# A change to a kernel

A Trainium2 kernel in raw Bass. Each change is traced through the code before it is run; then its result is given, and at the end why.

## The inputs

From the reference program:

~~~python
D_MODEL = 1024
BATCH = 1
SEQ = 512
DEPTH = 2
HEAD_DIM = 64
PLE_DIM = 256
GRID_W = 64
ROPE_THETA = 10000.0
RMS_EPS = 1e-6
D_FF = 2816
A_HEADS = 12
A_KV_HEADS = 4
A_GROUP = A_HEADS // A_KV_HEADS
A_RADIUS = 128
B_PAIRS = ((128, 1), (512, 4), (2048, 16))
B_SLOTS = 4
B_HEADS = B_SLOTS * len(B_PAIRS)
C_HEADS = D_MODEL // HEAD_DIM
NA_KH = 8
NA_KW = 16
A_Q = A_HEADS * HEAD_DIM
A_KV = A_KV_HEADS * HEAD_DIM
B_W = B_HEADS * HEAD_DIM
AB_IN = A_Q + 2 * A_KV + 3 * B_W
AB_OUT = A_Q + B_SLOTS * HEAD_DIM
C_IN = 3 * C_HEADS * HEAD_DIM
C_OUT = C_HEADS * HEAD_DIM
N_EVEN = (DEPTH + 1) // 2
N_ODD = DEPTH // 2
NEG_INF = -1e30
DEPTH_2 = 1
EPS = 1e-6
D_MIX = D_MODEL
HG_HEADS = 4
HG_DK = 128
HG_DV = 128
HG_WIDTH = HG_HEADS * HG_DV
HG_CHUNK = 64
NSA_HEADS = 8
NSA_KV_GROUPS = 2
NSA_HD = 64
NSA_WIDTH = NSA_HEADS * NSA_HD
NSA_KV = NSA_KV_GROUPS * NSA_HD
CMP_BLOCK = 32
CMP_STRIDE = 16
CMP_HIDDEN = 256
SEL_BLOCK = 64
N_SEL = 16
WINDOW = 512
Q_BLOCK = 128
TOP_K = 8
def setup_inputs(seed=0):
    out = dict(first_inputs(seed))
    for name, value in second_inputs(seed + 1).items():
        if name != "x":
            out[name + "_2"] = value
    return out
def setup_inputs(seed=0):
    import zlib
    import numpy as np
    out = dict(_drawn_inputs(seed))
    spreads = {}
    factors = {'sink_a': 56.32,
     'norm1_g_2': 2.969,
     'hg_norm_g_2': 16.467,
     'cmp_pos_k_2': 8.0,
     'cmp_b1_k_2': 60.97,
     'cmp_pos_v_2': 14.085,
     'cmp_b1_v_2': 64.0,
     'final_g_2': 7.93,
     'norm2_g_2': 4.7,
     'router_bias_2': 3.366}
    for name, (base, spread) in spreads.items():
        noise = np.random.default_rng([zlib.crc32(name.encode()), seed]).standard_normal(out[name].shape)
        drawn = base * np.exp(spread * noise) if base else spread * noise
        out[name] = __import__('jax').numpy.asarray(drawn.astype(out[name].dtype))
    for name, factor in factors.items():
        out[name] = (out[name] * factor).astype(out[name].dtype)
    return out
~~~

## The kernel

This version passes the check below. Parts that the changes do not touch are left out, as marked.

~~~python
from contextlib import ExitStack, contextmanager
import numpy as np
import concourse.bass as bass
from concourse import mybir
ALU = mybir.AluOpType
ACT = mybir.ActivationFunctionType
AX = mybir.AxisListType
F32 = mybir.dt.float32
F32R = mybir.dt.float32r
I32 = mybir.dt.int32
P = 128
T = 512
TT = T // P
D = 1024
KD = D // P
# ... lines 16 to 24 left out
TOP_K = 8
MAX_BLOCKS = T * TOP_K // P + N_EXP
MIN_BLOCKS = T * TOP_K // P
# ... lines 28 to 79 left out
        self.eng, self.sem, self.n, self.turn = eng, sem, 0, None
# ... lines 81 to 96 left out
def block_kernel(nc, dr, out, stop_at=None):
    with ExitStack() as ctx:
        def sb(name, n):
            return ctx.enter_context(nc.sbuf_tensor(name, [P, n], F32))
        def sem(name):
            return ctx.enter_context(nc.semaphore(name))
# ... lines 103 to 131 left out
        ps_t = ctx.enter_context(nc.psum_tensor("ps", [P, 8 * T], F32))
# ... lines 133 to 139 left out
        ps = tiles(ps_t[:, :], T)
# ... lines 141 to 209 left out
        def plan_ab():
            q, kk = tiles(big[:, 0:12 * T], T), tiles(big[:, 12 * T:20 * T], T)
            v = tiles(big[:, 20 * T:20 * T + 4 * D], D)
            units = []
            rows = [slice(64 * hf, 64 * hf + 64) for hf in range(2)]
            for p in range(6):
                for t in range(TT):
                    lo, hi = max(t - 1, 0), min(t + 2, TT)
                    n, a, b = (hi - lo) * P, (lo - t + 1) * P, 2 * (len(units) % 2)
                    units.append(dict(
                        mms=[(b + hf, 0, n, q[rows[hf], p, t * P:t * P + P], kk[rows[hf], p // 3, lo * P:hi * P])
# ... lines 221 to 226 left out
            for p in range(2):
                for t in range(TT):
                    tk = slice(t * P, t * P + P)
                    c0 = [[256 + (4 * g + 2 * p + hf) * HD for g in range(3)] for hf in range(2)]
                    units.append(dict(
                        mms=[(hf, 0, T, q[rows[hf], 6 + p, tk], kk[rows[hf], 2 + p, :]) for hf in range(2)]
                        + [(2 + hf, 0, P, q[rows[hf], 8 + p, tk], kk[rows[hf], 4 + p, tk]) for hf in range(2)]
                        + [(2 + hf, P, P, q[rows[hf], 10 + p, tk], kk[rows[hf], 6 + p, tk]) for hf in range(2)],
# ... lines 235 to 242 left out
        def plan_c():
            q, kk = tiles(big[:, 0:8 * T], T), tiles(big[:, 8 * T:16 * T], T)
            v = tiles(big[:, 16 * T:16 * T + 8 * D], D)
            units = []
            for p in range(8):
                for t in range(TT):
                    lo, b = C_LO[t], 2 * (len(units) % 2)
                    slot = len(units) // 2 % 3
                    units.append(dict(
                        mms=[(b + hf, 0, 256, q[64 * hf:64 * hf + 64, p, t * P:t * P + P], kk[64 * hf:64 * hf + 64, p, lo:lo + 256])
                             for hf in range(2)],
                        masks=[[(b + hf, 0, 256, mask[:, D * slot + T * (t % 2) + 256 * hf:D * slot + T * (t % 2) + 256 * hf + 256], 0)]
# ... lines 255 to 271 left out
        def plan_n():
# ... lines 273 to 275 left out
            rows = [slice(64 * hf, 64 * hf + 64) for hf in range(2)]
            units = []
            for p in range(4):
                for t in range(TT):
                    n, tk = (t + 1) * P, slice(t * P, t * P + P)
                    units.append(dict(
                        mms=[(2 * g + hf, n, qr[rows[hf], p, tk], kk[rows[hf], g, 0:n]) for g in range(2) for hf in range(2)],
# ... lines 283 to 285 left out
                        cmp=[(hf, q[rows[hf], p, tk], kcmp[rows[hf], :], (p * TT + t) * 32) for hf in range(2)]))
# ... lines 287 to 327 left out
        s_part = [xn_buf[:, 0:1536], xn_buf[:, 1536:3072], s_buf[:, 0:1536]]
        pt_part = [pt_buf[:, 0:1536], s_buf[:, 1536:3072]]
        v_shifted = sem("v_shifted")
        def scores_of(name, j, hf):
            a = 768 * hf if name == "ab" else 768 * hf + 256 * (j // 3 % 2)
            return s_part[j % 3][:, a:a + (768 if name == "ab" else 256)]
        def turned_of(name, j):
            return pt_part[j % 2] if name == "ab" else pt_part[j % 2][:, T * (j // 2 % 2):T * (j // 2 % 2) + T]
        S_SLOTS, PT_SLOTS = {"ab": 3, "c": 6}, {"ab": 2, "c": 4}
        negm_p, den_p, rden_p = ([small[:, a + 8 * j:a + 8 * j + 8] for j in range(2)] for a in (128, 144, 168))
        es_p, nsink = small[:, 160:168], small[:, 184:196]
        r_sb = acc[:, :]
        c_bias_in = [sem(f"c_bias_in{s}") for s in range(3)]
        p_in, p_upper, p_step = sem("p_in"), sem("p_upper"), sem("p_step")
        hg = {n: sem(f"hg_{n}") for n in ("mask_in", "sig", "ln", "diff", "e", "ql", "kl", "qk", "mul", "pv",
                                          "ex", "kx", "x_ps", "x_sb", "o_sq", "o_sum", "o_std", "o_out", "lbe")}
        cm = {n: sem(f"cm_{n}") for n in ("blk", "step")}
        rt = {n: sem(f"rt_{n}") for n in ("lg_sig",)}
        moe = {n: sem(f"moe_{n}") for n in ("sil_hid", "dn", "sh")}
        tab = {n: sem(f"tab_{n}") for n in (
            "const_in",
            "xt_ps", "xt_sb",
            "diag",
            "tok_ps", "tok_sb", "tok_out",
            "sel_rank",
            "pairs",
            "filled",
            "in",
            "scaled",
            "blocks", "ready")}
        gathered = [sem(f"gathered{s}") for s in range(2)]
        raw_in = [[sem(f"raw_in{s}{j}") for j in range(3)] for s in range(2)]
        raw_upper = [sem(f"raw_upper{j}") for j in range(3)]
        raw_parted = [sem(f"raw_parted{j}") for j in range(3)]
        bk = {n: sem(f"bk_{n}") for n in (
            "staged", "asked",
            "tx", "xh", "xt",
            "gua", "gu",
            "sil", "hid",
            "ht", "hth", "hts",
            "dn",
            "oev")}
# ... lines 370 to 376 stand in the diff
               [h_buf[:, 0:RAW], h_buf[:, RAW:2 * RAW], s_buf[:, RAW:2 * RAW]]]
        raw_hi = [hid_buf[:, 2 * j * RAW:(2 * j + 1) * RAW] for j in range(3)]
        raw_lo = [hid_buf[:, (2 * j + 1) * RAW:(2 * j + 2) * RAW] for j in range(3)]
        xg = [sq_buf[:, :], tmp_buf[:, :]]
        xgt_hi, xgt_lo = ([tiles(b[:, s * D:(s + 1) * D], P) for s in range(2)] for b in (w_hi_buf, w_lo_buf))
        o_sb = [stage_buf[:, s * D:(s + 1) * D] for s in range(2)]
        ht_at = 16384 + NS * SCMAX
        hid_t_hi, hid_t_lo = ([tiles(hid_buf[:, ht_at + (2 * j + s) * EXP_H:ht_at + (2 * j + s + 1) * EXP_H], P)
                               for s in range(2)] for j in range(2))
        tok = big[:, 12288:16384].rearrange("p (t n) -> p t n", n=D)
        x_tok, sh_tok = (b[:, :].rearrange("p (t n) -> p t n", n=D) for b in (mixed_buf, xn_buf))
        diag = tiles(pt_buf[:, 0:2 * D], P)
        g2_row, fin_row = rot[:, 0:D], [std[:, :], rstd[:, :]]
        rows = ([big[:, 12288 + r * D:12288 + (r + 1) * D] for r in range(4)] +
                [h_buf[:, r * D:(r + 1) * D] for r in range(4)] + [big[:, r * D:(r + 1) * D] for r in range(4, 12)])
        last_hi, last_lo = raw_hi[0], raw_lo[0]
        LATE = [(0, 4), (0, 5), (0, 6), (1, 4), (1, 5), (1, 6), (0, 7), (1, 7)] + [(t, k) for t in (2, 3) for k in range(4, 8)]
        late_row = {tk: rows[i] for i, tk in enumerate(LATE)}
        sil_b, hid_b = ([sil_buf[:, (2 * j + s) * EXP_H:(2 * j + s + 1) * EXP_H] for s in range(2)] for j in range(2))
        slot_r, slot_b, slot_w = (pt_buf[:, 1920 + 32 * j:1952 + 32 * j] for j in range(3))
        slot_f, slot_i = small[:, 0:32], small[:, 32:64].bitcast(I32)
        ssq, sdev, sinv = small[:, 64:68], small[:, 68:72], small[:, 72:76]
        before, iota_t = mask[:, 0:P], mask[:, P:P + T]
        iota_e2 = mask[:, 640:704]
        slot_no, tok_no = mask[:, 704:705], mask[:, 705:709]
        BLOCKS, NO_ROW = MAX_BLOCKS + 4, 4096
        tab_f, FAR = mask[:, 1024:1024 + BLOCKS], 16384
# ... lines 404 to 410 stand in the diff
        def u(phase):
            return BASE[phase][0]
        hg_b = [rstd[:, :]] + [xn_buf[:, (4 + hd) * T:(5 + hd) * T] for hd in range(1, 4)]
        hg_e = [tmp[:, 0, :], tmp[:, 1, :], s_buf[:, 5 * T:6 * T], s_buf[:, 6 * T:7 * T]]
        hg_kl, hg_ql = ([s_buf[:, (j + s) * T:(j + s + 1) * T] for s in range(2)] for j in (0, 2))
        cm_blk = [[mask[:, 1792 + l * 62:1792 + (l + 1) * 62] for l in range(16)],
                  [(acc if l < 8 else sq_buf)[:, (l // 8) * T + l % 8 * 62:(l // 8) * T + (l % 8 + 1) * 62] for l in range(16)]]
        cm_tok, cm_x, cm_t = mask[0:62, 1792:1792 + T], pt_buf[:, 5 * T:5 * T + 248], acc[:, 0:248]
        hg_masked = [tiles(b[:, 4 * T:5 * T], P) for b in (s_buf, pt_buf)]
        X_PAIRS = [(a, b) for a in range(TT) for b in range(a + 1, TT)]
        STAGES = ["ffn1_0", "mix_0", "ffn2_0", "ple_0", "ffn1_1", "mix_1", "ffn2_1", "ple_1", "mix_2", "moe"]
        if stop_at is not None:
            STAGES = STAGES[:STAGES.index(stop_at) + 1]
        ORDER = [ph for st in STAGES for ph in STAGE_PHASES[st]]
        def each_unit(eng, phase, part, work=None, lead=None, beside=0, hook=None):
            n = BASE[phase][1]
            step = 6 if phase.startswith("down") else 2
            then = ORDER[ORDER.index(phase) + 1:][:1]
            ahead = bool(then) and then[0] not in WHOLE
            def floats(j):
                return DOWN[j % 3] * P if phase.startswith("down") else UNIT
            def turn(i, last):
                for j in range(step):
                    if lead is not None and isinstance(i, int) and j == 1:
                        lead()
                    if not last or j + 2 < step:
                        part(phase, i, step, j + 2, floats((j + 2) % step))
                    if work is not None:
                        work(i, j)
            turns = n // step if ahead else n // step - 1
            if beside:
                with eng.Fori(0, beside) as i:
                    turn(i, False)
                work = None
                for i in range(beside, turns):
                    turn(i, False)
            elif hook is not None:
                for i in range(turns):
                    turn(i, False)
                    if i == 0:
                        hook()
            elif lead is not None:
# ... lines 453 to 463 left out
        def _(sp):
# ... lines 465 to 513 left out
            for st in STAGES:
# ... lines 515 to 531 left out
                elif st == "mix_1":
                    def bias(n):
                        sp.dma_start(mask[:, n % 3 * D:(n % 3 + 1) * D], dr["rpb"][n, :, :]).then_inc(c_bias_in[n % 3], 16)
# ... lines 535 to 543 left out
                    vs = tiles(big[:, 16 * T:16 * T + 8 * D], D)
# ... lines 545 to 617 left out
            if stop_at is None:
                for t in range(TT):
                    sp.wait_ge(fin["y"], t + 1)
                    sp.dma_start(out[t * P:(t + 1) * P, :], x_tok[:, t, :]).then_inc(out_done, 16)
# ... lines 622 to 627 left out
        def _(pe):
# ... lines 629 to 1066 left out
            def fill_table():
                for t in range(TT):
                    pe.wait_ge(tab["pairs"], t + 1)
                    pe.wait_ge(tab["scaled"], t + 1)
                    for k in range(TOP_K):
                        last = nc.tensor.matmul(ps[:, 6, 0:BLOCKS], at_r[t][:, k, :], at_b[t][:, k, :],
                                                start=(t == 0 and k == 0), stop=(t == TT - 1 and k == TOP_K - 1))
# ... lines 1074 to 1091 left out
            def turn_tokens(s, n, landed):
# ... lines 1093 to 1095 left out
                for k in range(KD):
                    last = nc.tensor.transpose(ps[:, k // 4, (k % 4) * P:(k % 4) * P + P], xg[s][:, k * P:k * P + P], eye[:, :])
# ... lines 1098 to 1107 left out
                    last.then_inc(bk["gua" if j == 0 else "gu"], 1)
            def turn_hidden(s, n):
                pe.wait_ge(bk["hid"], n + 1)
                for j in range(2):
                    last = nc.tensor.transpose(ps[:, 3, j * P:j * P + P], hid_b[s][:, j * P:j * P + P], eye[:, :])
                last.then_inc(bk["ht"], 1)
            def routed():
                pe.wait_ge(tab["ready"], 1)
                more_n = pe.value_load(n_more[0:1, 0:1], min_val=MIN_BLOCKS // 2 - 2, max_val=MAX_BLOCKS // 2 - 2)
                pe.sem_inc(bk["dn"], 1)
                pe.sem_inc(bk["oev"], 2)
                shared_between(range(4))
                turn_tokens(0, None, 16)
                shared_between(range(4, 6))
                turn_tokens(1, 1, 16)
                shared_between(range(6, KD))
                gate_up(0, 0)
                pe.wait_ge(moe["sh"], KD)
                turn_hidden(0, 0)
                def down(s, i, last=False):
                    pe.wait_ge(bk["hts"], i * 2 + (s + 1))
                    pe.wait_ge(raw_parted[2], i * 2 + (s + 1))
                    pe.wait_ge(bk["oev"], i * 2 + (s + 1))
                    wh, wl = (tiles(last_hi, D), tiles(last_lo, D)) if last else (tiles(raw_hi[2], D), tiles(raw_lo[2], D))
                    for n in range(2):
                        for j in range(2):
                            c = slice(n * T, (n + 1) * T)
                            done = three(ps[:, 4 + 2 * s + n, :], hid_t_hi[s][:, j, :], hid_t_lo[s][:, j, :],
                                         wh[:, j, c], wl[:, j, c], j == 0, j == 1)
                    done.then_inc(bk["dn"], 1)
                with pe.Fori(0, more_n + 1) as i:
                    for s in range(2):
                        turn_tokens(s, i * 2 + (s + 2), i * 16 + 32)
                        gate_up(1 - s, i * 2 + (s + 1))
                        down(s, i)
                        turn_hidden(1 - s, i * 2 + (s + 1))
                gate_up(1, more_n * 2 + 3)
                down(0, more_n + 1)
                turn_hidden(1, more_n * 2 + 3)
                down(1, more_n + 1, last=True)
                pe.wait_ge(bk["oev"], more_n * 2 + 6)
            def sum_rows():
# ... lines 1150 to 1160 stand in the diff
                    s = j % 2
                    pe.wait_ge(loaded[s], 16 * ((U + j) // 2 + 1))
                    w = tiles(stage[s], P)
                    for k in range(KD):
                        last = nc.tensor.matmul(ps[:, j, :], w[:, k, :], xn[:, k, :], start=(k == 0), stop=(k == KD - 1))
                    last.then_inc(units_done, 1)
            for st in STAGES:
                if st.startswith("ffn"):
                    ffn(st)
                elif st.startswith("ple"):
                    l = st[-1]
                    dense(f"pg_{l}", st)
                    pe.wait_ge(p_step, int(l) * 7 + 1)
                    U = u(f"pp_{l}")
                    pe.wait_ge(evac_done, U + 2)
                    for s in range(2):
                        pe.wait_ge(parted, CUT[f"pp_{l}"] + s + 1)
                        wh, wl = tiles(w_hi[s], T), tiles(w_lo[s], T)
                        for m in range(4):
                            for k in range(2):
                                c, t = slice(m * P, m * P + P), slice(k * T, k * T + T)
                                last = three(ps[:, 4 * s + m, :], wh[:, k, c], wl[:, k, c], p_hi[:, t], p_lo[:, t],
                                             k == 0, k == 1)
                            last.then_inc(units_done if m == 3 else p_step, 1)
                elif st == "mix_0":
                    pe.wait_ge(consts_in, 48)
                    dense("in_ab", st)
                    spread_rstd(st)
                    token_major("v_ab")
                    folded("ab")
                    dense("out_ab", "out_ab")
                elif st == "mix_1":
                    dense("in_c", st)
                    spread_rstd(st)
                    token_major("v_c")
                    folded("c")
                    dense("out_c", "out_c")
                elif st == "mix_2":
                    pe.wait_ge(evac_done, u("in_2") + 1)
                    norm_sum("norm1")
                    spread_factor("norm1")
                    dense("in_2", "norm1")
# ... lines 1203 to 1225 left out
        def _(act):
# ... lines 1227 to 1273 left out
            def norm(name, part=True, shift=None):
# ... lines 1275 to 1281 left out
                nc.scalar.activation(o, a, ACT.Sqrt, bias=eps_2 if name == "norm1" else eps[:, 0:1], scale=1.0 / D).then_inc(std_ready, 1)
# ... lines 1283 to 1357 left out
            def gated():
                units = n_units
                def evacuate(k, o):
                    act.wait_ge(att["pt_ready"], k + 1)
                    nc.scalar.activation(o, ps[:, 4 + k % 2, :], ACT.Copy).then_inc(att["pts"], 1)
                for i in range(len(units) + 2):
                    if i >= 2:
# ... lines 1365 to 1367 left out
                        for m, k in enumerate(units[j]["pieces"]):
                            evacuate(k, n_pt[j % 2][:, m * T:m * T + T])
                        if j == C_AT:
                            for hf in range(2):
                                evacuate(c_pieces[hf], c_pt[:, T * hf:T * hf + T])
# ... lines 1373 to 1436 left out
            for st in STAGES:
# ... lines 1438 to 1501 left out
                elif st == "moe":
                    def h_tokens(t):
                        act.wait_ge(tab["xt_ps"], t + 1)
                        b = 2 + 2 * (t % 2)
                        nc.scalar.activation(x_tok[:, t, :], ps_t[:, b * T:b * T + D], ACT.Copy).then_inc(tab["xt_sb"], 1)
# ... lines 1507 to 1517 left out
                    nc.scalar.activation(g2_row, ps_t[:, 0:D], ACT.Copy).then_inc(tab["tok_sb"], 1)
# ... lines 1519 to 1524 left out
                    for t in range(TT):
                        act.wait_ge(tab["tok_ps"], 2 + t + 1)
                        nc.scalar.activation(tok[:, t, :], ps_t[:, 2 * (t % 2) * T:2 * (t % 2) * T + D], ACT.Copy
# ... lines 1528 to 1536 left out
                    def shared_out(m):
                        act.wait_ge(moe["dn"], m + 1)
                        j, t = m // TT, m % TT
                        nc.scalar.activation(sh_tok[:, t, j * T:(j + 1) * T], ps[:, 4 + m % 4, :], ACT.Copy).then_inc(moe["sh"], 1)
# ... lines 1541 to 1545 left out
                    def tokens(s, n):
                        act.wait_ge(bk["tx"], n)
                        nc.scalar.activation(xgt_hi[s], tiles(ps_t[:, 0:D], P), ACT.Copy).then_inc(bk["xh"], 1)
                    def silu(s, n):
                        act.wait_ge(bk["gu"], n)
                        nc.scalar.activation(sil_b[s], ps[:, 2, 0:EXP_H], ACT.Silu).then_inc(bk["sil"], 1)
                    for m in range(KD):
                        shared_out(m)
                        if m == 1:
                            raw_part(0, 0, 16)
                        elif m == 3:
                            tokens(0, 1)
                            raw_part(0, 1, 16)
                        elif m == 5:
                            tokens(1, 2)
                    act.wait_ge(tab["blocks"], 1)
                    more_n = act.value_load(n_more[0:1, 0:1], min_val=MIN_BLOCKS // 2 - 2, max_val=MAX_BLOCKS // 2 - 2)
                    for s in range(2):
                        act.sem_inc(o_out[s], 16)
                    raw_part(1, 0, 16, (bk["gua"], 1))
                    silu(0, 1)
                    raw_part(1, 1, 16, (bk["gu"], 1))
                    def hidden_high(s, i):
                        act.wait_ge(bk["ht"], i * 2 + (s + 1))
                        nc.scalar.activation(hid_t_hi[s], tiles(ps[:, 3, 0:EXP_H], P), ACT.Copy).then_inc(bk["hth"], 1)
                    def evacuate(s, i):
                        act.wait_ge(bk["dn"], i * 2 + (s + 2))
                        act.wait_ge(o_out[s], i * 16 + 16)
                        b = 4 + 2 * s
                        nc.scalar.activation(o_sb[s], ps_t[:, b * T:b * T + D], ACT.Copy).then_inc(bk["oev"], 1)
                    with act.Fori(0, more_n + 1) as i:
                        for s in range(2):
                            hidden_high(s, i)
                            tokens(s, i * 2 + (s + 3))
                            raw_part(s, 2, i * 16 + 16, (bk["dn"], i * 2 + (s + 1)))
                            raw_part(s, 0, i * 16 + 32, (bk["gua"], i * 2 + (s + 2)))
                            silu(1 - s, i * 2 + (s + 2))
                            raw_part(s, 1, i * 16 + 32, (bk["gu"], i * 2 + (s + 2)))
                            evacuate(s, i)
                    hidden_high(0, more_n + 1)
                    raw_part(0, 2, more_n * 16 + 32, (bk["dn"], more_n * 2 + 3))
                    act.wait_ge(raw_in[1][2], more_n * 16 + 32)
                    act.wait_ge(bk["gua"], more_n * 2 + 4)
                    nc.scalar.activation(last_hi, raw[1][2], ACT.Copy).then_inc(raw_upper[2], 1)
# ... lines 1590 to 1601 stand in the diff
                        nc.scalar.activation(sdev[:, t:t + 1], ssq[:, t:t + 1], ACT.Sqrt, bias=eps[:, 0:1], scale=1.0 / D
                                             ).then_inc(fin["std"], 1)
        @block.gpsimd
        def _(pool):
            link = Chain(pool, pool_own)
            link(nc.gpsimd.memset(ones[:, :], 1.0))
            link(nc.gpsimd.memset(eps_2, EPS * EPS))
            nc.gpsimd.memset(eps[:, :], EPS).then_inc(set_up, 1)
            def lower(phase, turn, step, j, n=UNIT):
                s = j % 2
                pool.wait_ge(upper_done, turn * step + (CUT[phase] + j + 1))
                nc.gpsimd.tensor_tensor(w_lo[s][:, 0:n], stage[s][:, 0:n], w_hi[s][:, 0:n].bitcast(F32), ALU.subtract
                                        ).then_inc(parted, 1)
            def weights(phase):
                each_unit(pool, phase, lower)
            def hgrn():
                q, kk = tiles(big[:, R_HQ:R_HF], T), tiles(big[:, R_HF:R_HG], T)
                for i in range(28):
                    hd, lv = i // 7, i % 7
                    n = 8 * hd + lv
                    pool.wait_ge(hg["e"], i + 1)
                    if n >= 2:
                        pool.wait_ge(hg["qk"], n - 1)
                    half = 64 >> lv
                    o, a, b = (x.rearrange("p (n c) -> p n c", c=2 * half)[:, :, 0:half] for x in (hg_kl[n % 2], kk[:, hd, :], hg_e[i % 4]))
                    nc.gpsimd.tensor_tensor(o, a, b, ALU.mult).then_inc(hg["kl"], 1)
            for j in range(2):
                lower(ORDER[0], 0, 2, j)
            for st in STAGES:
                if st == "mix_1":
                    weights("in_c")
                    weights("v_c")
                    weights("out_c")
                elif st == "mix_2":
                    weights("in_2")
                    weights("tok_2")
                    hgrn()
                    for j in range(2):
                        lower("out_2", 0, 2, j)
                    weights("out_2")
                elif st != "moe":
                    if st == "mix_0":
# ... lines 1644 to 1646 left out
                else:
# ... lines 1648 to 1652 left out
                    for s in range(2):
                        link(nc.gpsimd.memset(xg[s], 0.0))
                    pool.wait_ge(tab["in"], 2)
                    more_n = pool.value_load(n_more[0:1, 0:1], min_val=MIN_BLOCKS // 2 - 2, max_val=MAX_BLOCKS // 2 - 2)
                    pool.wait_ge(tab["tok_out"], 16)
                    def gather(s, b, n):
                        nc.gpsimd.tensor_copy(idx[:, s:s + 1], tab_f[:, b]).then_inc(bk["staged"], 1)
                        pool.wait_ge(bk["staged"], n)
                        pool.sem_inc(bk["asked"], 1)
                        nc.gpsimd.indirect_dma_start(
                            out=xg[s], out_offset=None, in_=dr["tok"],
                            in_offset=bass.IndirectOffsetOnAxis(ap=idx[:, s:s + 1], axis=0),
                            bounds_check=T - 1, oob_is_err=False).then_inc(gathered[s], 16)
                    for s in range(2):
                        gather(s, slice(s, s + 1), s + 1)
                    pool.wait_ge(bk["tx"], 1)
                    gather(0, slice(2, 3), 3)
                    with pool.Fori(0, more_n) as i:
                        for s in range(2):
                            pool.wait_ge(bk["tx"], i * 2 + (s + 2))
                            gather(1 - s, bass.ds(i * 2 + (s + 3), 1), i * 2 + (s + 4))
                    pool.wait_ge(bk["tx"], more_n * 2 + 2)
                    gather(1, bass.ds(more_n * 2 + 3, 1), more_n * 2 + 4)
                    def fetch(row, t, k, done):
                        pool.sem_inc(bk["asked"], 1)
                        n = t * TOP_K + k
                        nc.gpsimd.indirect_dma_start(
                            out=row.bitcast(I32), out_offset=None, in_=dr["slots"].rearrange("b p n -> (b p) n"),
                            in_offset=bass.IndirectOffsetOnAxis(ap=slot_i[:, n:n + 1], axis=0)).then_inc(done, 16)
                    for s in range(2):
                        pool.wait_ge(o_out[s], more_n * 16)
                    for k in range(EARLY):
                        if k == 2:
                            pool.wait_ge(o_out[0], more_n * 16 + 16)
                            pool.wait_ge(bk["gu"], more_n * 2 + 4)
                        elif k == 3:
                            pool.wait_ge(o_out[1], more_n * 16 + 16)
                            pool.wait_ge(bk["dn"], more_n * 2 + 4)
                        for t in range(TT):
                            if k < 2 and t % 2 == 0:
                                pool.wait_ge(raw_parted[t // 2], more_n * 2 + (3 + k))
                            fetch(rows[k * TT + t], t, k, row_in[k])
                    for i, (t, k) in enumerate(LATE):
                        if i == 0:
                            for s in range(2):
                                pool.wait_ge(o_out[s], more_n * 16 + 32)
                            pool.wait_ge(o_out[0], more_n * 16 + 48)
# ... lines 1700 to 1706 stand in the diff
            dve.wait_ge(cols_in, 16)
            dve.wait_ge(set_up, 1)
            dve.sem_inc(evac_done, 2)
            dve.sem_inc(ada["used"], 8)
            def clear_squares():
                link(nc.vector.memset(acc[:, :], 0.0))
            def add_square(hm):
                link(nc.vector.tensor_tensor(sq[:, 0, :], hm, hm, ALU.mult))
                link(nc.vector.tensor_tensor(acc[:, :], acc[:, :], sq[:, 0, :], ALU.add))
            def inverse(name):
                dve.wait_ge(std_ready, NORM_N[name] + 1)
                nc.vector.reciprocal(inv_first if name == "first" else inv_tok, std_tok).then_inc(factor, 1)
            def norm(name, dst):
                gain = col(f"g_{name}")
                inverse(name)
                dve.wait_ge(factor, FACTOR_AT[name] + 2)
                for k in range(KD):
                    ins = nc.vector.scalar_tensor_tensor(out=dst[:, k, :], in0=h[:, k, :], scalar=gain[:, k:k + 1], in1=ps[:, SUM_BANK[name], :],
                                                         op0=ALU.mult, op1=ALU.mult)
                    ins.then_inc(xn_ready, 1)
            def raw_operand(name, m):
                if isinstance(m, int):
                    o, hi, a, g = x_lo[:, m, :], x_hi[:, m, :], h[:, m, :], col(f"g_{name}")[:, m:m + 1]
                else:
                    o, hi, a = (b[:, bass.ds(m * T, T)] for b in (x_lo_buf, x_hi_buf, h_buf))
                    g = col(f"g_{name}")[:, bass.ds(m, 1)]
                hi = hi.bitcast(F32)
                if name == "mix_1":
                    o, hi, a = o.rearrange("p (c r) -> p c r", r=8), hi.rearrange("p (c r) -> p c r", r=8), by_column(a)
                nc.vector.scalar_tensor_tensor(out=o, in0=a, scalar=g, in1=hi, op0=ALU.mult, op1=ALU.subtract).then_inc(x_ready, 1)
            def spread_scale(name):
                dve.wait_ge(factor, FACTOR_AT[name] + 2)
                return nc.vector.tensor_copy(rstd[:, :], ps[:, SUM_BANK[name], :])
            def scale(name):
                if name in BY_TOKEN:
                    inverse(name)
                    link(spread_scale(name))
                    return
                dve.wait_ge(std_ready, NORM_N[name] + 1)
                o, a = rstd[:, :], std[:, :]
                if name == "mix_1":
                    o, a = o.rearrange("p (c r) -> p c r", r=8), by_column(a)
# ... lines 1749 to 2118 left out
            def hgrn():
# ... lines 2120 to 2144 left out
                for n in range(33):
# ... lines 2146 to 2162 left out
                    if lv == 4:
# ... lines 2164 to 2166 left out
                        nc.vector.tensor_copy(xn_buf[:, 0:6 * P], ps_t[:, 2 * T:2 * T + 6 * P]).then_inc(hg["x_sb"], 1)
# ... lines 2168 to 2225 left out
            def tables():
                wr, sel = tiles(s_buf[:, 1024:1280], N_EXP), tiles(s_buf[:, 2560:2816], N_EXP)
                far, nth = tiles(s_buf[:, 2816:3072], N_EXP), tiles(s_buf[:, 3072:3328], N_EXP)
                terms = tiles(pt_buf[:, 0:TOP_K * N_EXP], N_EXP)
# ... lines 2230 to 2251 left out
                for t in range(TT):
                    ins = nc.vector.max(m8[:, t * TOP_K:(t + 1) * TOP_K], far[:, t, :])
# ... lines 2254 to 2260 left out
                for t in range(TT):
                    c = slice(t * TOP_K, (t + 1) * TOP_K)
                    nc.vector.tensor_tensor(at_r[t], iota_t[:, None, 0:P].to_broadcast([P, TOP_K, P]),
                                            slot_r[:, c, None].to_broadcast([P, TOP_K, P]), ALU.is_equal)
                    nc.vector.tensor_tensor(at_b[t], iota_t[:, None, 0:BLOCKS].to_broadcast([P, TOP_K, BLOCKS]),
                                            slot_b[:, c, None].to_broadcast([P, TOP_K, BLOCKS]), ALU.is_equal
# ... lines 2267 to 2273 left out
                for t in range(TT):
                    for k in range(TOP_K):
                        n = t * TOP_K + k
                        ins = nc.vector.scalar_tensor_tensor(
                            out=terms[:, k, :], in0=nth[:, t, :], scalar=float(k + 1), in1=wr[:, t, :],
                            op0=ALU.is_equal, op1=ALU.mult, accum_out=slot_w[:, n:n + 1])
# ... lines 2280 to 2288 left out
            def routed():
# ... lines 2290 to 2294 left out
                    dve.wait_ge(bk["sil"], n)
                    nc.vector.tensor_tensor(hid_b[s], sil_b[s], ps[:, 2, EXP_H:2 * EXP_H], ALU.mult).then_inc(bk["hid"], 1)
                def tokens(s, n):
                    dve.wait_ge(bk["xh"], n)
                    nc.vector.tensor_tensor(xgt_lo[s], tiles(ps_t[:, 0:D], P), xgt_hi[s].bitcast(F32), ALU.subtract
                                            ).then_inc(bk["xt"], 1)
                dve.wait_ge(tab["in"], 2)
                dve.sem_inc(tab["ready"], 1)
                more_n = dve.value_load(n_more[0:1, 0:1], min_val=MIN_BLOCKS // 2 - 2, max_val=MAX_BLOCKS // 2 - 2)
                raw_part(0, 0, 1)
                tokens(0, 1)
                raw_part(0, 1, 1)
                tokens(1, 2)
                hidden(0, 1)
                raw_part(1, 0, 2)
                raw_part(1, 1, 2)
                def hidden_low(s, i):
                    dve.wait_ge(bk["hth"], i * 2 + (s + 1))
                    nc.vector.tensor_tensor(hid_t_lo[s], tiles(ps[:, 3, 0:EXP_H], P), hid_t_hi[s].bitcast(F32),
                                            ALU.subtract).then_inc(bk["hts"], 1)
                with dve.Fori(0, more_n + 1) as i:
                    for s in range(2):
                        hidden_low(s, i)
                        tokens(s, i * 2 + (s + 3))
                        raw_part(s, 2, i * 2 + (s + 1))
                        hidden(1 - s, i * 2 + (s + 2))
                        raw_part(s, 0, i * 2 + (s + 3))
                        raw_part(s, 1, i * 2 + (s + 3))
                hidden_low(0, more_n + 1)
                raw_part(0, 2, more_n * 2 + 3)
                dve.wait_ge(raw_upper[2], more_n * 2 + 4)
                nc.vector.tensor_tensor(last_lo, raw[1][2], last_hi.bitcast(F32), ALU.subtract).then_inc(raw_parted[2], 1)
                hidden(1, more_n * 2 + 4)
                hidden_low(1, more_n + 1)
            def add_row(n):
                k, t = n // TT, n % TT
                if t == 0:
                    dve.wait_ge(row_in[k], 64)
                if k >= 1:
                    dve.wait_ge(fin["row"], n - TT + 1)
                w = slot_w[:, t * TOP_K + k:t * TOP_K + k + 1]
                nc.vector.scalar_tensor_tensor(out=sh_tok[:, t, :], in0=rows[n], scalar=w, in1=sh_tok[:, t, :],
                                               op0=ALU.mult, op1=ALU.add).then_inc(fin["row"], 1)
# ... lines 2338 to 2352 stand in the diff
                    link(nc.vector.reciprocal(sinv[:, t:t + 1], sdev[:, t:t + 1]))
                    for n in range(2):
                        c = slice(n * T, (n + 1) * T)
# ... lines 2356 to 2361 stand in the diff
                        final_norm(t - 1)
                final_norm(TT - 1)
            for st in STAGES:
                if st.startswith("ffn"):
                    ffn(st)
                elif st.startswith("ple"):
                    l = st[-1]
                    scale(st)
                    g = tiles(big[:, 0:8 * T], T)
                    U = u(f"pg_{l}")
                    for m in range(KD):
                        dve.wait_ge(units_done, U + m + 1)
                        if m >= 2:
                            dve.wait_ge(gate_ready, KD * GATED[st] + m - 1)
                        nc.vector.tensor_tensor(tmp[:, m % 2, :], ps[:, m % 2, :], rstd[:, :], ALU.mult).then_inc(evac_done, 1)
                        if m == 2 and st in ADA_SUMS:
                            modulation(st)
                        if m == 3:
                            dve.wait_ge(p_upper, int(l) + 1)
                            nc.vector.tensor_tensor(p_lo, p_buf, p_hi.bitcast(F32), ALU.subtract).then_inc(p_step, 1)
                    U = u(f"pp_{l}")
                    dve.wait_ge(gate_ready, KD * GATED[st] + KD)
                    for s in range(2):
                        for m in range(4):
                            k = 4 * s + m
                            if m == 3:
                                dve.wait_ge(units_done, U + s + 1)
                            else:
                                dve.wait_ge(p_step, int(l) * 7 + 3 * s + m + 2)
                            link(nc.vector.tensor_tensor(g[:, k, :], g[:, k, :], ps[:, k, :], ALU.mult))
                            nc.vector.tensor_tensor(h[:, k, :], h[:, k, :], g[:, k, :], ALU.add).then_inc(h_ready, 1)
                        dve.wait_ge(h_ready, H_AT[st] - KD + 4 * s + 4)
                        dve.sem_inc(evac_done, 1)
                    if l == "0" and stop_at != st:
                        for k in range(KD):
                            dve.wait_ge(x_hi_ready, PART_AT["ffn1_1"] + k + 1)
                            raw_operand("ffn1_1", k)
                elif st == "mix_0":
                    dve.wait_ge(consts_in, 48)
                    scale(st)
                    nc.vector.tensor_tensor(cos_r, cos, rstd[:, :], ALU.mult)
                    link(nc.vector.tensor_tensor(sin_r, sin, rstd[:, :], ALU.mult))
# ... lines 2404 to 2409 left out
                    token_units("v_ab", 0, 3, 20 * T, D)
# ... lines 2411 to 2414 left out
                elif st == "mix_1":
# ... lines 2416 to 2420 left out
                    token_units("v_c", 0, 2, 16 * T, 2 * D)
# ... lines 2422 to 2528 left out
def _lay_out(i):
# ... lines 2530 to 2535 left out
    for l in range(2):
        for k, n in enumerate(("ffn1", "ffn2")):
            g, up = f(f"{n}_w_gate")[l], f(f"{n}_w_up")[l]
            both = np.concatenate([g.reshape(D, NF, 1, P), up.reshape(D, NF, 1, P)], axis=2).reshape(D, 2 * FF)
# ... lines 2540 to 2558 left out
    a["rpb"] = np.stack(bias, axis=1).reshape(8, 2, 2, 2, P, 256).transpose(0, 2, 4, 3, 1, 5).reshape(16, P, D)
# ... lines 2560 to 2573 left out
    a["exp_dn"] = dn.reshape(N_EXP, 2, P, D).transpose(0, 2, 1, 3).reshape(N_EXP, P, -1)
# ... lines 2575 to 2590 left out
def _program(nc, arrays, stop_at=None):
    dr = {n: nc.dram_tensor(f"in_{n}", a.shape, F32, kind="ExternalInput").ap() for n, a in arrays.items()}
    dr["tok"] = nc.dram_tensor("tokens", [T, D], F32, kind="Internal").ap()
    dr["slots"] = nc.dram_tensor("slot_rows", [MAX_BLOCKS, P, D], I32, kind="Internal").ap()
    out = nc.dram_tensor("out_0", [T, D], F32, kind="ExternalOutput").ap()
    block_kernel(nc, dr, out, stop_at)
def kernel(**inputs):
# ... lines 2598 to 2603 left out
    return np.ascontiguousarray(r.results[0]["out_0"]).reshape(1, T, D)
~~~

## The check

Each version is built for the chip and then run in the instruction-level simulator with its race detector on. The run must end, and the outputs must be finite and agree with the reference within bounds. A version can fail by a data race, a semaphore race, a deadlock, NaN or inf, wrong values, a read of memory that it has not written, or a refusal by the build. The simulator fills memory that was never written with NaN and refuses most reads of bytes that still belong to an earlier tile.

## Change 1, to the kernel above

~~~diff
--- before.py
+++ after.py
@@ -370,7 +370,6 @@
         o_out = [sem(f"o_out{s}") for s in range(2)]
         ROWS, EARLY = 16, 4
         row_in = [sem(f"row_in{r}") for r in range(EARLY)]
-        row_last = [sem(f"row_last{t}") for t in range(TT)]
         fin = {n: sem(f"fin_{n}") for n in ("row", "mm", "sum", "std", "y")}
         RAW = 2048
         raw = [[big[:, 12288:14336], big[:, 14336:16384], s_buf[:, 0:RAW]],
@@ -404,7 +403,7 @@
         at_r = [tiles(big[:, 8192 + t * TOP_K * P:8192 + (t + 1) * TOP_K * P], P) for t in range(TT)]
         at_b = [tiles(big[:, t * TOP_K * BLOCKS:(t + 1) * TOP_K * BLOCKS], BLOCKS) for t in range(TT)]
         lg_t = tmp_buf[0:N_EXP, 0:T]
-        eye_w = [xg[1][:, j * P:(j + 1) * P] for j in range(8)] + [xg[0][:, j * P:(j + 1) * P] for j in range(4)]
+        eye_w = [xg[1][:, j * P:(j + 1) * P] for j in range(8)] + [xg[0][:, j * P:(j + 1) * P] for j in range(8)]
         idx = mask[:, 1400:1402].bitcast(I32)
         n_more = mask[:, 1404:1405].bitcast(I32)
         block_row = mask[0:1, 2752:2752 + P].bitcast(I32)
@@ -1150,11 +1149,14 @@
                 for t in range(TT):
                     if t == 0:
                         pe.wait_ge(tab["scaled"], TT + 1)
-                    pe.wait_ge(row_in[t], 64 + 48)
-                    for k in range(EARLY, 7):
+                    for k in range(EARLY, TOP_K):
+                        if k == EARLY:
+                            pe.wait_ge(row_in[t], 64 + 48)
+                        elif k == TOP_K - 1:
+                            pe.wait_ge(row_in[t], 64 + 64)
                         for c in range(2):
-                            last = nc.tensor.matmul(ps[:, 2 * t + c, :], eye_w[3 * t + k - EARLY], late_row[t, k][:, c * T:(c + 1) * T],
-                                                    start=(k == EARLY), stop=(k == 6))
+                            last = nc.tensor.matmul(ps[:, 2 * t + c, :], eye_w[4 * t + k - EARLY], late_row[t, k][:, c * T:(c + 1) * T],
+                                                    start=(k == EARLY), stop=(k == TOP_K - 1))
                     last.then_inc(fin["mm"], 1)
             def expert_gu(U, units):
                 for j in units:
@@ -1590,12 +1592,12 @@
                     silu(1, more_n * 2 + 4)
                     evacuate(0, more_n + 1)
                     hidden_high(1, more_n + 1)
-                    evacuate(1, more_n + 1)
                     act.wait_ge(bk["tx"], more_n * 2 + 4)
                     for j, w in enumerate(eye_w):
-                        n = j // 3 * TOP_K + EARLY + j % 3
+                        n = j // 4 * TOP_K + EARLY + j % 4
                         last = nc.scalar.activation(w, eye[:, :], ACT.Copy, scale=slot_w[:, n:n + 1])
                     last.then_inc(tab["scaled"], 1)
+                    evacuate(1, more_n + 1)
                     for t in range(TT):
                         act.wait_ge(fin["sum"], t + 1)
                         link(nc.scalar.activation(sil_buf[:, :], sh_tok[:, t, :], ACT.Square, accum_out=ssq[:, t:t + 1]))
@@ -1700,7 +1702,7 @@
                         if k == 7 and t == 0:
                             pool.wait_ge(o_out[1], more_n * 16 + 48)
                         pool.wait_ge(fin["row"], max(i, k == 4 and 4 * t) + 1)
-                        fetch(rows[i], t, k, row_last[t] if k == 7 else row_in[t])
+                        fetch(rows[i], t, k, row_in[t])
         @block.vector
         def _(dve):
             link = Chain(dve, dve_own)
@@ -2338,15 +2340,15 @@
             def combine():
                 for n in range(EARLY * TT):
                     add_row(n)
+                def gated_early(t):
+                    y = sh_tok[:, t, :]
+                    dve.wait_ge(fin["row"], (EARLY - 1) * TT + t + 1)
+                    link(nc.vector.tensor_tensor(y, y, g2_row, ALU.mult))
+                    link(nc.vector.tensor_tensor(y, y, x_tok[:, t, :], ALU.add))
                 def add_late(t):
                     y = sh_tok[:, t, :]
                     dve.wait_ge(fin["mm"], t + 1)
-                    dve.wait_ge(fin["row"], (EARLY - 1) * TT + t + 1)
-                    link(nc.vector.tensor_tensor(y, y, ps_t[:, 2 * t * T:2 * t * T + D], ALU.add))
-                    dve.wait_ge(row_last[t], 16)
-                    w = slot_w[:, t * TOP_K + 7:t * TOP_K + 8]
-                    link(nc.vector.scalar_tensor_tensor(out=y, in0=late_row[t, 7], scalar=w, in1=y, op0=ALU.mult, op1=ALU.add))
-                    link(nc.vector.tensor_tensor(y, y, g2_row, ALU.mult))
+                    link(nc.vector.tensor_tensor(x_tok[:, t, :], ps_t[:, 2 * t * T:2 * t * T + D], g2_row, ALU.mult))
                     nc.vector.tensor_tensor(y, y, x_tok[:, t, :], ALU.add).then_inc(fin["sum"], 1)
                 def final_norm(t):
                     dve.wait_ge(fin["std"], t + 1)
@@ -2356,6 +2358,8 @@
                         ins = nc.vector.scalar_tensor_tensor(out=x_tok[:, t, c], in0=sh_tok[:, t, c], scalar=sinv[:, t:t + 1],
                                                              in1=fin_row[n], op0=ALU.mult, op1=ALU.mult)
                     ins.then_inc(fin["y"], 1)
+                for t in range(TT):
+                    gated_early(t)
                 for t in range(TT):
                     add_late(t)
                     if t >= 1:
~~~

### Trace

1. The diff, hunk by hunk.
- `row_last` (four semaphores) is removed.
- `eye_w` grows from 8+4 to 8+8 tiles of [128,128], in `xg[1]` and `xg[0]`.
- `sum_rows` on TensorE takes k = 4..7 instead of 4..6. It waits `row_in[t]` at 112 before k=4 and at 128 before k=7, uses `eye_w[4 * t + k - EARLY]`, and writes banks 2t, 2t+1.
- ScalarE fills 16 tiles with n = `j // 4 * TOP_K + EARLY + j % 4`, and `evacuate(1, more_n + 1)` moves after that fill.
- The Pool late `fetch` increments `row_in[t]` for k=7 too.
- VectorE gains `gated_early(t)`. `add_late` becomes ps * g2 into `x_tok`, then y += `x_tok`. A first loop over t is added.

2. Indices of `eye_w`. t=0 uses 0..3, t=1 uses 4..7, t=2 uses 8..11, t=3 uses 12..15. On ScalarE, j=0 gives n=4, j=3 gives 7, j=4 gives 12, j=7 gives 15, j=15 gives 3*8+4+3=31. The pairs agree with t*8+k. `slot_w` is 32 wide and `tables` writes column n for all t and k, so column 31 is written. `xg[0]` is the destination of a D-wide gather and is sliced up to `k * P + P` = 1024 by `turn_tokens`, so 8 tiles fit exactly.

3. Are the new bytes of `xg[0]`, columns 512..1023, still in use when ScalarE fills them? The last reader is a token transpose. The fill follows `act.wait_ge(bk["tx"], more_n * 2 + 4)`. The transposed blocks number 2 + 2*(more_n+1) = 2*more_n+4, so all transposes are complete. The gathers were landed before those transposes. Closed by that wait.

4. Does the moved `evacuate(1, more_n + 1)` stall anything? It waits `bk["dn"]` at 2*more_n+5 with s=1, i=more_n+1: i*2+3 = 2*more_n+5. PE gives one `sem_inc` plus 2*(more_n+1)+2 downs = 2*more_n+5, none of which needs the fill. The fill itself waits only on `tx`. PE then waits `bk["oev"]` at 2*more_n+6: 2 from `sem_inc` and 2*(more_n+2) evacuations give 2*more_n+6. It is met without `tab["scaled"]`. No cycle. The same wait puts the evacuation reads of banks 4..7 before the `sum_rows` writes there.

5. `tab["scaled"]` at TT+1 = 5: the fill's last activation carries the increment, and earlier activations of the strict FIFO queue write the other tiles. The increment sits on the last of the series exactly as the wait expects. One more piece: all 16 precede the increment, so PE finds all 16.

6. Banks 0..3 for t=0,1: bank 3 was read by `hidden_high` and `hidden_low`. PE's last `down(1, ..., last=True)` waits `bk["hts"]` at 2*more_n+4, which follows those reads. Bank 2 was read by `hidden`, and `turn_hidden` waits `bk["hid"]`. Token reads of banks 0,1 precede the last gate-up through lines partly left out, and those are unchanged. Nothing new enters here.

7. VectorE combine. `gated_early(t)` waits `fin["row"]` at 12+t+1, the last early addition into `sh_tok[:, t, :]`. With t=0 that is 13, with t=3 it is 16 = all rows. Two linked operations then compute y*g2 + x. `add_late(t)` overwrites `x_tok[:, t, :]` with ps*g2 and adds it. Algebra: (early + late)*g2 + x equals early*g2 + x + late*g2. The old `x_tok` has been consumed by the linked add, and `link` runs through `dve_own`. The product has one PSUM input, and the output goes to SBUF, which is legal for VectorE. `final_norm(t-1)` writes `x_tok` of another t. Values agree.

8. Does `add_late` still need the removed `row_last` wait? VectorE no longer reads `late_row[t, 7]`; PE does, after waiting 128. The removed wait goes with the removed read, so only PE's waits guard the rows.

9. Early semaphores. `fetch(rows[k * TT + t], t, k, row_in[k])` gives four increments of 16 per k: 64. VectorE waits `row_in[k]` at 64. Can a late k=7 increment fill that? For t=1, the k=4 fetch waits `fin["row"]` at max(3,4)+1 = 5, which is after `add_row(4)` and its wait on `row_in[1]`. (1,7) comes at i=7 behind it in Pool's program. For t=3, k=4 waits 13, after `add_row(12)`. t=0 waits 1. So every late increment comes after the 64 wait has passed. This closes.

10. Late semaphores. Can the k=7 increment fill PE's wait for k=4..6? For t=2 the Pool loop runs i=8..11: (2,4), (2,5), (2,6), (2,7). Each adds 16 to `row_in[2]`: total 64+64 = 128. Between them the only wait is `pool.wait_ge(fin["row"], max(i, k == 4 and 4 * t) + 1)`, with values 9, 10, 11, 12. `fin["row"]` is raised by VectorE's early additions, none of which depends on a late row landing. PE gives Pool no signal between its 112 and 128 waits. All four gathers can therefore be in flight together.

11. PE's `pe.wait_ge(row_in[t], 64 + 48)` needs 48 of the 64 possible increments. The Trainium skill's DMA page says each of the 16 engines posts its own +1, that engines finish independently, and that two DMAs in flight sharing one semaphore let a later DMA's completions fill the count meant for an earlier one. Numbers for t=2: (2,4) and (2,5) complete give 96, 8 engines of (2,6) give 104, 8 engines of (2,7) give 112. The wait passes with half of (2,6) not landed, and PE multiplies `late_row[2, 6]` while it is written.

12. Is t=0 saved by its gate? (0,7) is i=6 and waits `o_out[1]` at more_n*16+48, the last store of output rows, plus `fin["row"]` at 7. Neither says that (0,4)..(0,6) have landed. The same holds for (1,7). In the version before, k=7 used `row_last[t]`, so 112 was the whole total of `row_in[t]` and admitted only one set of increments. Now t=0, t=2 and t=3 have an ambiguous threshold.

13. The 128 wait before k=7 is the full total, so that one is sound. It does not repair the reads already issued for k=4..6.

14. Weighing. Indices, buffers, banks, the moved evacuation and the algebra close. The remaining fault is the 112 wait on `row_in[t]`, which for t=0, t=2 and t=3 either (t,6) or (t,7) increments can meet. The lack of order is in the code on every schedule, though a stale read occurs only on some. The forecast is a report of a semaphore race on `row_in`, ahead of any data race on the rows or wrong sums.

Verdict before the run: it fails with a semaphore race (chance of passing: 6 in 100).

### Result

The version failed with a semaphore race.

~~~text
SemaphoreRace: PE (I-7599) waits for semaphore $243 row_in0 >= 112, which can be met by Pool (I-10482) (incremented it to 16), Pool (I-10486) (incremented it to 32), Pool (I-10491) (incremented it to 48), Pool (I-10495) (incremented it to 64), Pool (I-10563) (incremented it to 80), Pool (I-10568) (incremented it to 96), Pool (I-10573) (incremented it to 112) and also by Pool (I-10482) (incremented it to 16), Pool (I-10486) (incremented it to 32), Pool (I-10491) (incremented it to 48), Pool (I-10495) (incremented it to 64), Pool (I-10568) (incremented it to 96), Pool (I-10573) (incremented it to 112), Pool (I-10594) (incremented it to 128): on hardware the wait may pass after either.
~~~

## Trying a fix

Steps 10 and 11 found this fault. On `row_in0`, the wait at 112 is met with Pool I-10563 (80 in the message) or without it, once I-10594 adds its 16. PE needs one wait at the full total, 128, before k=4; this keeps `row_last` removed.

~~~diff
--- before.py
+++ after.py
@@ -1150,9 +1150,6 @@
                     if t == 0:
                         pe.wait_ge(tab["scaled"], TT + 1)
+                    pe.wait_ge(row_in[t], 64 + 64)
                     for k in range(EARLY, TOP_K):
-                        if k == EARLY:
-                            pe.wait_ge(row_in[t], 64 + 48)
-                        elif k == TOP_K - 1:
-                            pe.wait_ge(row_in[t], 64 + 64)
                         for c in range(2):
                             last = nc.tensor.matmul(ps[:, 2 * t + c, :], eye_w[4 * t + k - EARLY], late_row[t, k][:, c * T:(c + 1) * T],
~~~

Each `row_in[t]` receives four early and four late increments of 16, exactly 128, so only all eight gathers meet the wait. VectorE's wait at 64 stays sound, because the late gathers come after it. Pool's late loop waits on nothing that `sum_rows` supplies, so the later wait adds no cycle. The risk left is a hidden fault in the new `x_tok` writes, the 16 `eye_w` tiles or the left-out lines; the trace closed the printed ones. Chance of passing: 91 in 100.

The patched version passed the check.

The run confirms that one wait for 128 removes the semaphore race in the simulator; the patched version was not run on a chip. It cures the fault but orders more than the data needs: the matmuls for k=4 to 6 now also wait for k=7, and that overlap is given up. "PE needs one wait at the full total" is too strong: a separate semaphore for k=7, with 112 kept, would also make each threshold a full total.

## Why change 1 failed

The deciding rule is in the message and in the Trainium skill's DMA page: two DMAs in flight sharing a semaphore let the later one's increments fill the earlier one's count. Before the change k=7 counted on `row_last[t]`, so 112 was the full total of `row_in[t]`.

By that page a chip could be harmed too: the matmuls for k=4 to 6 could read rows not yet landed. That was not run.

The trace in hindsight. The forecast was right, by the right cause. Step 11 decided it, with steps 10 and 12 showing that k=7 may be in flight beside the rows before it.

Step 3's "The gathers were landed before those transposes" rests on left-out lines of `turn_tokens`, and step 6 names left-out lines for banks 0 and 1. The patched version keeps the moved `evacuate`, the 16 `eye_w` tiles and the new combine, so its pass supports steps 2 to 7 in the simulator. The message names `row_in0`. The same ambiguity for t=2 and t=3 follows from the code and was not separately reported; the patched line serves all four.

To carry over. When a gather's completion is moved onto a semaphore that already has an intermediate wait, check that the new increment is ordered after that wait, or after the increments that the wait counts. Either order makes it safe, as with VectorE's wait at 64. With neither, the threshold no longer says which rows landed.
